# A change to a kernel

A Trainium2 kernel in raw Bass. Each change is traced through the code before it is run; then its result is given, and at the end why.

## The inputs

From the reference program:

~~~python
D_MODEL = 1024
BATCH = 1
SEQ = 128
DEPTH = 2
DEC_BATCH = 1
DEC_SEQ = 512
PAST_LEN = 128
GRID_W = 64
EPS = 1e-6
F_MIN = 1e-20
CHUNK = 64
H_A = 8
DK_A = 128
DV_A = D_MODEL // H_A
F_A = H_A * DK_A
DVT_A = H_A * DV_A
HGRN_IN = F_A + DVT_A + F_A + F_A + DVT_A
H_B = 4
DK_B = D_MODEL // 2 // H_B
DV_B = D_MODEL // H_B
KT_B = H_B * DK_B
DVT_B = H_B * DV_B
QKV_B = 2 * KT_B + DVT_B
GLA_RANK = 16
GATE_NORM = 16.0
CONV_K = 3
GLA_IN = QKV_B + DVT_B + 2 * GLA_RANK
P_HEADS = 8
N_KEYS = 128
N_EXPERTS = N_KEYS * N_KEYS
P_TOPK = 16
P_QDIM = 256
P_HALF = P_QDIM // 2
PEER_CHUNK = 128
N_A = (DEPTH + 1) // 2
N_B = DEPTH // 2
kernel_name = "hybrid_hgrn2_gla_peer_diffusion_step"
f32 = jnp.float32
_drawn_inputs = setup_inputs
def setup_inputs(seed: int = 0) -> dict:
    key = jax.random.key(seed)
    ks = jax.random.split(key, 26)
    nrm = lambda k, shape, s: jax.random.normal(k, shape, jnp.float32) * s
    return {
        "x_prompt": nrm(ks[0], (BATCH, SEQ, D_MODEL), 1.0),
        "x_sample": nrm(ks[1], (DEC_BATCH, DEC_SEQ, D_MODEL), 1.0),
        "state_hgrn": nrm(ks[2], (DEC_BATCH, N_A, 2, H_A, DK_A, DV_A), 0.5),
        "state_gla": nrm(ks[3], (DEC_BATCH, N_B, 2, H_B, DK_B, DV_B), 1.0),
        "c": nrm(ks[4], (DEC_BATCH, D_MODEL), 1.0),
        "c_ctx": nrm(ks[5], (D_MODEL,), 1.0),
        "ada_w": nrm(ks[6], (DEPTH, D_MODEL, 6 * D_MODEL), 0.5 * D_MODEL ** -0.5),
        "ada_b": nrm(ks[7], (DEPTH, 6 * D_MODEL), 0.02),
        "norm1_w": 1.0 + nrm(ks[8], (DEPTH, D_MODEL), 0.02),
        "norm2_w": 1.0 + nrm(ks[9], (DEPTH, D_MODEL), 0.02),
        "final_norm_w": 1.0 + nrm(ks[10], (D_MODEL,), 0.02),
        "hgrn_w_in": nrm(ks[11], (N_A, D_MODEL, HGRN_IN), D_MODEL ** -0.5),
        "hgrn_lb": nrm(ks[12], (N_A, 2, F_A), 0.5),
        "hgrn_gnorm_w": 1.0 + nrm(ks[13], (N_A, DV_A), 0.02),
        "hgrn_w_out": nrm(ks[14], (N_A, DVT_A, D_MODEL), DVT_A ** -0.5),
        "gla_w_in": nrm(ks[15], (N_B, D_MODEL, GLA_IN), D_MODEL ** -0.5),
        "gla_conv_w": nrm(ks[16], (N_B, CONV_K, CONV_K, QKV_B), 1.0 / CONV_K),
        "gla_w_gate": nrm(ks[17], (N_B, 2, GLA_RANK, KT_B), GLA_RANK ** -0.5),
        "gla_b_gate": nrm(ks[18], (N_B, 2, KT_B), 0.1),
        "gla_gnorm_w": 1.0 + nrm(ks[19], (N_B, DV_B), 0.02),
        "gla_w_out": nrm(ks[20], (N_B, DVT_B, D_MODEL), DVT_B ** -0.5),
        "peer_w_q": nrm(ks[21], (DEPTH, D_MODEL, P_HEADS * P_QDIM), D_MODEL ** -0.5),
        "peer_keys": nrm(ks[22], (DEPTH, P_HEADS, 2, N_KEYS, P_HALF), P_HALF ** -0.5),
        "peer_u": nrm(ks[23], (DEPTH, N_EXPERTS, D_MODEL), D_MODEL ** -0.5),
        "peer_v": nrm(ks[24], (DEPTH, N_EXPERTS, D_MODEL), 0.5),
    }
def setup_inputs(seed=0):
    import zlib
    import numpy as np
    out = dict(_drawn_inputs(seed))
    spreads = {}
    factors = {'state_hgrn': 8.0,
     'state_gla': 5.08,
     'norm2_w': 3.202,
     'final_norm_w': 2.923,
     'hgrn_gnorm_w': 5.205,
     'gla_gnorm_w': 8.0}
    for name, (base, spread) in spreads.items():
        noise = np.random.default_rng([zlib.crc32(name.encode()), seed]).standard_normal(out[name].shape)
        drawn = base * np.exp(spread * noise) if base else spread * noise
        out[name] = __import__('jax').numpy.asarray(drawn.astype(out[name].dtype))
    for name, factor in factors.items():
        out[name] = (out[name] * factor).astype(out[name].dtype)
    return out
~~~

## The kernel

This version passes the check below. Parts that the changes do not touch are left out, as marked.

~~~python
import numpy as np
from contextlib import ExitStack
import concourse.bass as bass
from concourse import mybir
F32 = mybir.dt.float32
F32R = mybir.dt.float32r
BF16 = mybir.dt.bfloat16
U32 = mybir.dt.uint32
I32 = mybir.dt.int32
ALU = mybir.AluOpType
ACT = mybir.ActivationFunctionType
AX = mybir.AxisListType
P = 128
D = 1024
DC = D // P
# ... lines 16 to 26 left out
DEPTH = 2
KEYS = 128
TOPK = 16
PH = 8
STORE = 64
TD = 384
TG = 2
# ... lines 34 to 38 left out
VEC = {}
def stage_semaphores(nc, stack, suffix):
    made = []
    def sem(name):
        made.append(nc.alloc_semaphore(f"{name}{suffix}"))
        return made[-1]
# ... lines 45 to 48 left out
    return sem
def alone(eng, passed):
    eng.sem_inc(passed, 1)
# ... lines 52 to 55 left out
class Mixer:
    def __init__(self, kind):
        self.gla = kind == "gla"
        self.heads = 4 if self.gla else 8
        self.dv = D // self.heads
# ... lines 61 to 71 left out
        self.turns = self.nch + self.extra
def build_program(nc, a, out, upto=99):
    x_sp = nc.dram_tensor("xT_spill", [P, DC, T], F32, kind="Internal").ap()
    og_sp = nc.dram_tensor("og_spill", [DC, P, T], F32, kind="Internal").ap()
    gates_dram = nc.dram_tensor("gates", [KEYS, P, TD], F32, kind="Internal").ap()
    ctx = ExitStack()
    with ctx:
        c = {}
        for name, shape, dt in [
# ... lines 81 to 87 stand in the diff
        x_saved = nc.alloc_semaphore("x_saved")
        setup(nc, a, c, x_sp, x_saved)
        if upto < 1:
            return
        for layer in range(DEPTH):
            mx = Mixer("gla" if layer % 2 else "hgrn")
            with nc.sbuf_tensor(f"h_hi{layer}", [P, DC, T], F32R) as h_hi, \
                    nc.sbuf_tensor(f"h_lo{layer}", [P, DC, T], F32R) as h_lo:
                mixer(nc, a, c, mx, h_hi, h_lo, og_sp, out, layer, x_saved)
# ... lines 97 to 99 left out
                with nc.sbuf_tensor(f"ctx_index{layer}", [P, TG * PH * TOPK], I32) as ctx_index, \
                        nc.sbuf_tensor(f"ctx_gate{layer}", [P, TG * PH * TOPK], F32) as ctx_gate:
                    with nc.sbuf_tensor(f"chosen{layer}", [P, 4, NT, PH, TOPK], F32) as chosen:
# ... lines 103 to 108 left out
def vec_rows(a):
    r = lambda ap: ap.rearrange("(n p) -> n p", p=P)
    return [
# ... lines 112 to 114 left out
        ("lb", a["hgrn_lb"].rearrange("o d (n p) -> (o d n) p", p=P), 16),
# ... lines 116 to 119 left out
        ("c_ctx", r(a["c_ctx"]), 8),
        ("pad", None, P - 83),
        ("ada_b", a["ada_b"].rearrange("l (n p) -> (l n) p", p=P), 96),
        ("conv8", a["gla_conv_w"].rearrange("o y x (n p) -> (o y x n) p", p=P)[P:P + 16, :], 16),
        ("pad2", None, 16),
        ("conv", a["gla_conv_w"].rearrange("o y x (n p) -> (o y x n) p", p=P)[0:P, :], P),
    ]
def setup(nc, a, c, x_sp, x_saved):
# ... lines 128 to 134 stand in the diff
        rows = sb("param_rows", [P, 3, P])
        xin = sb("xin", [P, NT, D])
        ada = [sb(f"ada{i}", [P, DC, NB]) for i in range(4)]
# ... lines 138 to 145 stand in the diff
        xorf = sb("xorf", [P, P])
        low = sb("low", [P, P])
        l0 = sb("l0", [P, 16])
        l1 = sb("l1", [P, 16])
        pt = [s.enter_context(nc.psum_tensor(f"pt{i}", [P, 4, P], F32)) for i in range(2)]
        mod_row = [sb(f"mod_row{i}", [P, NB]) for i in range(2)]
        sq = [sb(f"sq{i}", [P, T]) for i in range(2)]
        pc = [s.enter_context(nc.psum_tensor(f"pc{i}", [P, NB // P, 2], F32)) for i in range(2)]
        pa = [s.enter_context(nc.psum_tensor(f"pa{i}", [P, 512], F32)) for i in range(2)]
        rows_in, x_in, consts, tr, ev, vecs, cready = (sem(n) for n in
            ("rows_in", "x_in", "consts", "tr", "ev", "vecs", "cready"))
        ada_in = [sem(f"ada_in{i}") for i in range(4)]
        ada_mm, row_out, row_turned, mod_done, iot, sig, rows_z, squared, gathered = (sem(n) for n in
            ("ada_mm", "row_out", "row_turned", "mod_done", "iot", "sig", "rows_z", "squared", "gathered"))
        ada_hi_done, ada_lo_done = sem("ada_hi_done"), sem("ada_lo_done")
        col = 0
        loads = []
        for name, view, n in vec_rows(a):
            VEC[name] = col
# ... lines 165 to 170 left out
        def _(sp):
# ... lines 172 to 174 left out
            for n in range(NALL):
                if n >= 4:
                    sp.wait_ge(ada_lo_done, n - 3)
                w = a["ada_w"][n // NBL].rearrange("(k p) n -> p k n", p=P)
                sp.dma_start(ada[n % 4][:, :, :], w[:, :, n % NBL * NB:(n % NBL + 1) * NB]).then_inc(ada_in[n % 4], 16)
# ... lines 180 to 182 left out
        def _(pool):
# ... lines 184 to 188 left out
            pool.memset(c["ones_d"][:, :], 1.0 / D)
# ... lines 190 to 192 left out
            pool.memset(fold[:, :], 0.0)
            pool.drain()
            pool.affine_select(out=fold[:, :], in_=fold[:, :], compare_op=ALU.not_equal,
                               fill=1.0, base=0, pattern=[[-1, 2]], channel_multiplier=1)
            pool.drain()
            pool.affine_select(out=fold[:, :], in_=fold[:, :], compare_op=ALU.not_equal,
# ... lines 199 to 204 left out
            for k in range(1, DC):
                pool.wait_ge(squared, k + 1)
                pool.tensor_tensor(c["acc"][:, :], c["acc"][:, :], sq[k % 2][:, :], ALU.add)
                pool.drain().then_inc(gathered, 1)
        @block.scalar
        def _(act):
# ... lines 211 to 214 left out
            act.activation(c["ident_r"][:, :], c["ident"][:, :], ACT.Copy)
            for g in range(3 + 10):
                act.wait_ge(tr, g + 1)
                if g < 3:
                    act.activation(c["vec"][:, g * P:(g + 1) * P], pt[g % 2][:, 0, :], ACT.Copy).then_inc(ev, 1)
                else:
                    q = g - 3
                    t, k = q // 2, 4 * (q % 2)
                    act.activation(xT[:, k:k + 4, t * P:(t + 1) * P], pt[g % 2][:, :, :], ACT.Copy).then_inc(ev, 1)
        @block.vector
        def _(dve):
# ... lines 226 to 231 left out
            for l, m in enumerate(LEVELS[3:]):
                nc.vector.tensor_scalar(low[:, :], xorf[:, :], float(m), None, ALU.is_ge)
                dve.drain()
                nc.vector.scalar_tensor_tensor(c["level_mask"][:, 1 + l, :], xorf[:, :], float(2 * m), low[:, :],
# ... lines 236 to 239 left out
            lbr = c["vec"][:, VEC["lb"]:VEC["lb"] + 16]
# ... lines 241 to 247 left out
            nc.vector.tensor_sub(c["lb"][:, :], l1[:, :], l1[:, :])
            dve.drain()
            nc.vector.tensor_scalar(c["oml"][:, :], c["lb"][:, :], -1.0, 1.0, ALU.mult, ALU.add)
            dve.wait_ge(sig, 1)
            for v, name in ((0, "c"), (1, "c_ctx")):
                nc.vector.tensor_mul(cs[:, v, :], sg[:, v, :], c["vec"][:, VEC[name]:VEC[name] + DC])
            dve.drain()
            for v in range(2):
                nc.vector.tensor_copy(cs4[:, :, v], cs[:, v, :])
            dve.drain()
            for v in range(2):
                nc.vector.tensor_sub(cs4[:, :, 2 + v], cs[:, v, :], cs4[:, :, v].bitcast(F32))
            dve.drain().then_inc(cready, 1)
            NCB = NB // P
            def add_bias(n):
                l, at = n // NBL, n % NBL * NCB
                bias = c["vec"][:, VEC["ada_b"] + 48 * l + at:VEC["ada_b"] + 48 * l + at + NCB]
                dve.wait_ge(row_turned, n + 1)
                nc.vector.tensor_tensor(c["mod"][:, l, at:at + NCB, :], pc[n % 2][:, :, :],
                                        bias.unsqueeze(2).to_broadcast([P, NCB, 2]), ALU.add).then_inc(mod_done, 1)
            for n in range(NALL):
                dve.wait_ge(ada_hi_done, n + 1)
                if n >= 2:
                    dve.wait_ge(ada_mm, n - 1)
                nc.vector.tensor_sub(ada_lo[n % 2][:, :, :], ada[n % 4][:, :, :], ada_hi[n % 2][:, :, :].bitcast(F32)) \
                    .then_inc(ada_lo_done, 1)
                if n >= 2:
                    add_bias(n - 2)
            add_bias(NALL - 2)
# ... lines 277 to 279 left out
        def _(act):
# ... lines 281 to 287 left out
            def split(n):
                act.wait_ge(ada_in[n % 4], n // 4 * 16 + 16)
                if n >= 2:
                    act.wait_ge(ada_mm, n - 1)
                act.activation(ada_hi[n % 2][:, :, :], ada[n % 4][:, :, :], ACT.Copy).then_inc(ada_hi_done, 1)
# ... lines 293 to 297 left out
            for n in range(NALL):
# ... lines 299 to 302 left out
                act.wait_ge(ada_mm, n + 1)
                if n >= 2:
                    act.wait_ge(row_turned, n - 1)
                act.activation(mod_row[n % 2][0:4, :], pa[n % 2][0:4, :], ACT.Copy).then_inc(row_out, 1)
        @block.tensor
        def _(pe):
# ... lines 309 to 325 left out
            def turn(n):
                pe.wait_ge(row_out, n + 1)
                if n >= 2:
                    pe.wait_ge(mod_done, n - 1)
# ... lines 330 to 332 left out
                last.then_inc(row_turned, 1)
            for n in range(NALL):
                if n >= 2:
                    pe.wait_ge(row_out, n - 1)
                for w, done in ((0, ada_hi_done), (1, ada_lo_done)):
                    pe.wait_ge(done, n + 1)
                    part = (ada_hi, ada_lo)[w][n % 2]
# ... lines 340 to 342 left out
                last.then_inc(ada_mm, 1)
# ... lines 344 to 346 left out
class Norm:
    def __init__(self, nc, c, h_hi, h_lo, layer, which, sem, y, rows, spread_s, spread_c):
        self.nc, self.c, self.h_hi, self.h_lo, self.layer = nc, c, h_hi, h_lo, layer
# ... lines 350 to 355 left out
        self.summed, self.inverted, self.rooted, self.spread_done, self.y_done, self.hi_done, self.lo_done = (
            sem(n) for n in ("n_summed", "n_inverted", "n_rooted", "n_spread_done", "n_y_done", "n_hi_done",
# ... lines 358 to 372 left out
    def high(self, act, k):
        act.wait_ge(self.y_done, k + 1)
        for v, cols in parts():
            last = act.activation(self.h_hi[:, k, cols], self.y[k % 3][:, cols], ACT.Identity,
                                  bias=self.c["mod"][:, self.layer, self.sh + k, v:v + 1])
        last.then_inc(self.hi_done, 1)
    def vector(self, dve):
# ... lines 380 to 386 left out
            nc.vector.scalar_tensor_tensor(c["scale_w"][:, :, v], c["mod"][:, self.layer, self.sc:self.sc + DC, v], 1.0,
                                           c["vec"][:, self.w0:self.w0 + DC], ALU.add, ALU.mult)
# ... lines 389 to 397 left out
        def low(k):
            dve.wait_ge(self.hi_done, k + 1)
            for v, cols in parts():
                last = nc.vector.scalar_tensor_tensor(self.h_lo[:, k, cols], self.y[k % 3][:, cols],
                                                      c["mod"][:, self.layer, self.sh + k, v:v + 1],
                                                      self.h_hi[:, k, cols].bitcast(F32), ALU.add, ALU.subtract)
            last.then_inc(self.lo_done, 1)
# ... lines 405 to 424 left out
def mixer(nc, a, c, mx, h_hi, h_lo, og_sp, out, layer, x_saved):
# ... lines 426 to 441 left out
    with ExitStack() as s:
        sb = lambda n, sh, dt=F32: s.enter_context(nc.sbuf_tensor(f"{n}_{tag}", sh, dt))
        sem = stage_semaphores(nc, s, f"_{tag}")
        ps = lambda n, sh: s.enter_context(nc.psum_tensor(f"{n}_{tag}", sh, F32))
        w_raw = [sb(f"w_raw{i}", [P, DC, P]) for i in range(2)]
        w_hi = [sb(f"w_hi{i}", [P, DC, P], F32R) for i in range(2)]
        w_lo = [sb(f"w_lo{i}", [P, DC, P], F32R) for i in range(2)]
# ... lines 449 to 467 left out
        (w_hi_done, w_lo_done, proj, copied, f_ready, ln_done, b_ready, pool_diff, e_ready, exp_done, qk_ready,
         ex_ready, turned, turned_out, kv, s_done, att, masked, o_done, o_out, s_in, s_out, og_done, og_out) = (
            sem(n) for n in ("w_hi_done", "w_lo_done", "proj", "copied", "f_ready", "ln_done", "b_ready",
# ... lines 471 to 473 left out
        weighted, dve_diff, sig_done, q_sig_done, sp_passed, act_passed = (sem(n) for n in
            ("weighted", "dve_diff", "sig_done", "q_sig_done", "sp_passed", "act_passed"))
        w_loaded = [sem(f"w_loaded{i}") for i in range(2)]
        if mx.gla:
            wg = sb("wg", [P, 2, P])
            lowT = sb("lowT", [P, T])
            wg_in, wg_zero, conv_done, v_ready = (sem(n) for n in ("wg_in", "wg_zero", "conv_done", "v_ready"))
        block = s.enter_context(nc.Block())
        nm = Norm(nc, c, h_hi, h_lo, layer, 0, sem, [ex[:, 0, i, :] for i in range(3)], pO[:, 1, 0:NT], pX[:, :, :],
                  pO[:, 0, :])
        PRE = 1 if mx.gla else 0
# ... lines 485 to 489 left out
        def loaded_value(h, j):
            b = j % 2
            low = PRE if b == 0 else 0
# ... lines 493 to 524 left out
        def _(sp):
            def load(h, j):
                if split_free(h, j) is not None:
                    sp.wait_ge(w_lo_done, split_free(h, j))
# ... lines 529 to 531 left out
            def load_gates(h):
                for d in range(2):
                    sp.dma_start(wg[96 + 16 * d:112 + 16 * d, d, :],
                                 a["gla_w_gate"][0, d][:, bass.ds(h * P, P)]).then_inc(wg_in, 16)
            def head(h, final):
# ... lines 537 to 539 left out
                sp.dma_start(S[:, 0, 0, :], s0[0][bass.ds(h, 1)].rearrange("o p v -> p (o v)")).then_inc(s_in, 16)
                sp.dma_start(S[:, 1, 3, :], s0[1][bass.ds(h, 1)].rearrange("o p v -> p (o v)")).then_inc(s_in, 16)
# ... lines 542 to 549 left out
                sp.dma_start(og_sp[bass.ds(h * NV, NV)].rearrange("n p t -> p n t"), og[:, :, :]).then_inc(og_out, 16)
# ... lines 551 to 557 left out
            sp.sem_inc(s_out, 32)
            sp.sem_inc(og_out, 16)
            if mx.gla:
                sp.dma_start(w_raw[0][:, :, :], w_in[:, :, 3104 - P:3104]).then_inc(w_loaded[0], 16)
# ... lines 562 to 573 left out
        def _(pool):
            def lo(h, j):
                pool.wait_ge(w_hi_done, chunks_done(h, j))
                b = j % 2
                pool.tensor_tensor(w_lo[b][:, :, :], w_raw[b][:, :, :], w_hi[b][:, :, :].bitcast(F32),
                                   ALU.subtract).then_inc(w_lo_done, 1)
# ... lines 580 to 592 left out
            if mx.gla:
                pool.memset(wg[:, :, :], 0.0)
                pool.drain().then_inc(wg_zero, 1)
                pool.wait_ge(w_hi_done, 1)
                pool.tensor_tensor(w_lo[0][:, :, :], w_raw[0][:, :, :], w_hi[0][:, :, :].bitcast(F32),
                                   ALU.subtract).then_inc(w_lo_done, 1)
# ... lines 599 to 606 left out
        def _(act):
            def hi(h, j):
                b = j % 2
                act.wait_ge(w_loaded[b], loaded_value(h, j))
                if used(h, j) is not None:
                    act.wait_ge(proj, used(h, j))
                act.activation(w_hi[b][:, :, :], w_raw[b][:, :, :], ACT.Copy).then_inc(w_hi_done, 1)
# ... lines 614 to 672 left out
            def turned_copies(h):
                for g in range(NG):
                    n = min(8, NTR - 8 * g)
                    act.wait_ge(turned, h * NG + (g + 1))
                    act.activation(tt[:, 8 * g:8 * g + n, :], pA[g % 2][:, 0:n, :], ACT.Copy).then_inc(turned_out, 1)
# ... lines 678 to 686 left out
            def head(h, final):
# ... lines 688 to 734 left out
                for t in range(NT):
                    act.wait_ge(o_done, h * NT + (1 + t + 1))
                    act.activation(oT[:, bass.ds(h * NV, NV), t * P:(t + 1) * P],
                                   pO[:, 0:NV, :], ACT.Copy).then_inc(o_out, 1)
                    if t == 2 and not final:
                        log_f(h + 1)
            act.sem_inc(o_out, 1)
            nm.root(act)
            if mx.gla:
                act.wait_ge(w_loaded[0], 16)
                act.activation(w_hi[0][:, :, :], w_raw[0][:, :, :], ACT.Copy).then_inc(w_hi_done, 1)
# ... lines 746 to 752 left out
            if mx.gla:
                for i, cols in halves():
                    act.wait_ge(proj, i + 1)
                    act.activation(lowT[:, cols], pp[i][:, 0:HALF], ACT.Copy).then_inc(copied, 1)
# ... lines 757 to 766 left out
        def _(dve):
# ... lines 768 to 807 left out
            dve.sem_inc(masked, 1)
            def decay_step(h, n):
# ... lines 810 to 817 left out
                if n == 0:
                    dve.wait_ge(sig_done, h + 1)
                    for d in range(2):
                        oml = c["oml"][:, bass.ds(h + 8 * d, 1)]
                        nc.vector.tensor_scalar(t2[:, d, :], g2[:, d, :], oml, c["lb"][:, bass.ds(h + 8 * d, 1)],
                                                ALU.mult, ALU.add)
# ... lines 824 to 926 left out
        def _(pe):
            pe.sem_inc(o_done, 1)
# ... lines 929 to 931 left out
            def project(h, j):
                pe.wait_ge(w_lo_done, chunks_done(h, j))
                for i, cols in halves():
                    free(h, j, i)
                    split_product(nc, pp[i][:, 0:HALF], w_hi[j % 2], w_lo[j % 2], h_hi, h_lo, cols).then_inc(proj, 1)
# ... lines 937 to 1008 left out
            pe.wait_ge(w_lo_done, 1)
# ... lines 1010 to 1016 left out
def mix_out(nc, a, c, mx, h_hi, h_lo, og_sp, x_sp, layer):
    NV, H = mx.nv, mx.heads
    AHEAD = 2
# ... lines 1020 to 1022 left out
    with ExitStack() as s:
        sb = lambda n, sh, dt=F32: s.enter_context(nc.sbuf_tensor(f"{n}_mo{layer}", sh, dt))
        sem = stage_semaphores(nc, s, f"_mo{layer}")
        ps = lambda n, sh: s.enter_context(nc.psum_tensor(f"{n}_mo{layer}", sh, F32))
# ... lines 1027 to 1031 left out
        w_raw = [sb(f"w_raw{i}", [P, DC, P]) for i in range(AHEAD)]
        w_hi = [sb(f"w_hi{i}", [P, DC, P], F32R) for i in range(AHEAD)]
        w_lo = [sb(f"w_lo{i}", [P, DC, P], F32R) for i in range(AHEAD)]
# ... lines 1035 to 1037 left out
        (sq_act, sq_dve, summed, inverted, rooted, spread_done, sig_done, gate_done, y_done, hi_done,
         lo_done, w_hi_done, w_lo_done, proj, added, x_ready, squared) = (sem(n) for n in (
            "sq_act", "sq_dve", "summed", "inverted", "rooted", "spread_done", "sig_done", "gate_done",
            "y_done", "hi_done", "lo_done", "w_hi_done", "w_lo_done", "proj", "added", "x_ready", "squared"))
        x_in = sem("x_in")
        og_in = [sem(f"og_in{i}") for i in range(4)]
        w_loaded = [sem(f"w_loaded{i}") for i in range(AHEAD)]
# ... lines 1045 to 1047 left out
        def _(sp):
            def weights(j):
                sp.dma_start(w_raw[j % AHEAD][:, :, :], w_out[:, :, j * P:(j + 1) * P]).then_inc(w_loaded[j % AHEAD], 16)
# ... lines 1051 to 1058 left out
            for j in range(AHEAD, DC):
                sp.wait_ge(w_lo_done, j - AHEAD + 1)
                weights(j)
        @block.gpsimd
        def _(pool):
            def low(j):
                pool.wait_ge(w_hi_done, j + 1)
                if j >= AHEAD:
                    pool.wait_ge(proj, 2 * (j - AHEAD) + 2)
                pool.tensor_tensor(w_lo[j % AHEAD][:, :, :], w_raw[j % AHEAD][:, :, :],
                                   w_hi[j % AHEAD][:, :, :].bitcast(F32), ALU.subtract).then_inc(w_lo_done, 1)
# ... lines 1070 to 1077 left out
        def _(act):
            def high(j):
# ... lines 1080 to 1082 left out
                act.activation(w_hi[j % AHEAD][:, :, :], w_raw[j % AHEAD][:, :, :], ACT.Copy).then_inc(w_hi_done, 1)
# ... lines 1084 to 1093 left out
            for k in range(DC):
                act.wait_ge(y_done, k + 1)
                act.activation(h_hi[:, k, :], y[k % 3][:, :], ACT.Copy).then_inc(hi_done, 1)
# ... lines 1097 to 1105 left out
        def _(pe):
# ... lines 1107 to 1114 left out
            def spread(g):
                for t in range(NT):
                    dst = spread_s[g % 2][:, t, :] if t < NT - 1 else spread_c[g % 2][:, :]
                    last = nc.tensor.matmul(dst, inv[:, g * NT + t:g * NT + t + 1].to_broadcast([P, P]),
                                            c["ident"][:, :], start=True, stop=True)
                last.then_inc(spread_done, 1)
            def terms(j, k, i, cols):
                b = j % AHEAD
                for w, x_ in ((w_hi[b], h_hi), (w_hi[b], h_lo), (w_lo[b], h_hi)):
                    last = nc.tensor.matmul(pp[b][i][:, 0:HALF], w[:, k, :], x_[:, k, cols],
                                            start=(k == 0 and w is w_hi[b] and x_ is h_hi),
                                            stop=(k == DC - 1 and w is w_lo[b]))
# ... lines 1127 to 1132 left out
            for k in range(DC):
                pe.wait_ge(lo_done, k + 1)
                for j in range(AHEAD):
                    if k == 0:
                        pe.wait_ge(w_lo_done, j + 1)
# ... lines 1138 to 1143 left out
            for j in range(AHEAD, DC):
                pe.wait_ge(w_lo_done, j + 1)
# ... lines 1146 to 1151 left out
        def _(dve):
            def gated(k):
                dve.wait_ge(gate_done, k + 1)
                nc.vector.scalar_tensor_tensor(oT[:, k, :], oT[:, k, :], c["vec"][:, gw + k % NV:gw + k % NV + 1],
# ... lines 1156 to 1163 left out
            def low(k):
                dve.wait_ge(hi_done, k + 1)
                nc.vector.tensor_sub(h_lo[:, k, :], y[k % 3][:, :], h_hi[:, k, :].bitcast(F32)).then_inc(lo_done, 1)
# ... lines 1167 to 1173 left out
            nc.vector.tensor_scalar(inv, rows, float(D / mx.dv), EPS, ALU.mult, ALU.add)
# ... lines 1175 to 1177 left out
            for k in range(DC):
# ... lines 1179 to 1181 left out
                low(k)
# ... lines 1183 to 1188 left out
            for k in range(DC):
                for i in range(2):
                    dve.wait_ge(proj, 2 * k + i + 1)
                    src = pp[k % AHEAD][i]
                    for v, c0, c1 in ((0, 0, HALF),) if i == 0 else ((0, HALF, TS), (1, TS, T)):
                        last = nc.vector.scalar_tensor_tensor(c["x"][:, k, c0:c1], src[:, c0 - i * HALF:c1 - i * HALF],
                                                              c["mod"][:, layer, k + 16, v:v + 1], x[:, k, c0:c1],
                                                              ALU.mult, ALU.add)
# ... lines 1197 to 1203 left out
def retrieve(nc, a, c, h_hi, h_lo, chosen, layer):
# ... lines 1205 to 1208 left out
    with ExitStack() as s:
        sb = lambda n, sh, dt=F32: s.enter_context(nc.sbuf_tensor(f"{n}_re{layer}", sh, dt))
        sem = stage_semaphores(nc, s, f"_re{layer}")
        ps = lambda n, sh: s.enter_context(nc.psum_tensor(f"{n}_re{layer}", sh, F32))
        w_raw = [sb(f"w_raw{i}", [P, DC, P]) for i in range(2)]
        w_hi = [sb(f"w_hi{i}", [P, DC, P], F32R) for i in range(2)]
        w_lo = [sb(f"w_lo{i}", [P, DC, P], F32R) for i in range(2)]
# ... lines 1216 to 1223 left out
        ctop = sb("ctop", [P, NT, TOPK])
        cpos = sb("cpos", [P, NT, TOPK], U32)
        pq = [ps(f"pq{i}", [P, 512]) for i in range(2)]
        pk = ps("pk", [P, P])
        pS = [ps(f"pS{i}", [P, 8, P]) for i in range(2)]
        y = [sb(f"y{i}", [P, T]) for i in range(3)]
        w_hi_done, w_lo_done, proj, q_out, k_turned, k_out, scored, read = (sem(n) for n in
            ("w_hi_done", "w_lo_done", "proj", "q_out", "k_turned", "k_out", "scored", "read"))
# ... lines 1232 to 1237 stand in the diff
        def _(sp):
            with sp.Fori(0, PH) as h:
                for b in range(2):
                    sp.wait_ge(w_lo_done, h * 2 + (b + 1))
                    sp.dma_start(w_raw[b][:, :, :], w_q[:, :, bass.ds(h * (2 * P) + b * P, P)]) \
                        .then_inc(w_loaded[b], 16)
# ... lines 1244 to 1257 stand in the diff
            act.sem_inc(q_out, 2)
            def hi(h, b):
                act.wait_ge(w_loaded[b], h * 16 + 16)
                act.wait_ge(proj, h * 4 + (2 * b + 2))
                act.activation(w_hi[b][:, :, :], w_raw[b][:, :, :], ACT.Copy).then_inc(w_hi_done, 1)
            def copies(h, b):
                act.wait_ge(scored, h * 2 + (b + 1))
                act.wait_ge(k_turned, h * 2 + (2 + b + 1))
                act.activation(kT[b][:, :], pk[:, :], ACT.Copy).then_inc(k_out, 1)
# ... lines 1267 to 1284 stand in the diff
            pe.sem_inc(k_turned, 2)
            pe.sem_inc(scored, 2)
            def project(h, b):
                pe.wait_ge(k_loaded[b], h * 16 + 16)
                pe.wait_ge(k_out, h * 2 + (1 + b))
                nc.tensor.transpose(pk[:, :], kraw[b][:, :], c["ident"][:, :]).then_inc(k_turned, 1)
                pe.wait_ge(w_lo_done, h * 2 + (2 + b + 1))
                for i, cols in halves():
                    pe.wait_ge(q_out, h * 4 + (1 + 2 * b + i))
                    split_product(nc, pq[i][:, 0:HALF], w_hi[b], w_lo[b], h_hi, h_lo, cols).then_inc(proj, 1)
            def scores(h, b):
                pe.wait_ge(q_out, h * 4 + (2 + 2 * b + 2))
                pe.wait_ge(k_out, h * 2 + (1 + b + 1))
                pe.wait_ge(read, h * 2 + (b + 1))
                for t in range(NT):
                    last = nc.tensor.matmul(pS[b][:, t, :], qT[b][:, t * P:(t + 1) * P], kT[b][:, :],
                                            start=True, stop=True)
                last.then_inc(scored, 1)
            nm.tensor(pe)
            pe.wait_ge(k_loaded[0], 16)
# ... lines 1305 to 1318 stand in the diff
                for t in range(NT):
                    nc.vector.max(top_[:, t, 0:8], values(t))
                dve.drain()
                for t in range(NT):
                    nc.vector.max_index(idx_[:, t, 0:8], top_[:, t, 0:8], values(t))
                    nc.vector.match_replace(left[:, t, :], top_[:, t, 0:8], values(t), LOWEST)
                dve.drain()
                for t in range(NT):
                    nc.vector.max(top_[:, t, 8:16], left[:, t, :])
# ... lines 1328 to 1331 left out
            dve.sem_inc(read, 2)
            with dve.Fori(0, PH) as h:
# ... lines 1334 to 1338 left out
                for rows, n, at in ((slice(0, 4), 16, 0), (slice(4, 8), 4, 64), (slice(8, 16), 1, 80)):
                    r = rows.stop - rows.start
                    first = top[:, 0, :, rows].unsqueeze(3).to_broadcast([P, NT, r, n])
                    second = top[:, 1, :, 0:n].unsqueeze(2).to_broadcast([P, NT, r, n])
                    nc.vector.tensor_tensor(cand[:, :, at:at + r * n].rearrange("p t (r n) -> p t r n", n=n),
                                            first, second, ALU.add)
                for f, b in ((2, 0), (3, 1)):
                    nc.vector.tensor_copy(chosen[:, f, :, bass.ds(h, 1), :].rearrange("p t o k -> p t (o k)"), idx[:, b])
                dve.drain()
                best16(lambda t: cand[:, t, :], crest, ctop, cpos)
                dve.drain()
# ... lines 1350 to 1355 stand in the diff
    BY_POOL = 4
    NL_T = TD // P
    PER = TD // UNIT
    PER_STORE = STORE // UNIT
    LOOK = 2 * TOPK
    with ExitStack() as s:
        sb = lambda n, sh, dt=F32: s.enter_context(nc.sbuf_tensor(f"{n}_ro{layer}", sh, dt))
        sem = stage_semaphores(nc, s, f"_ro{layer}")
        ps = lambda n, sh: s.enter_context(nc.psum_tensor(f"{n}_ro{layer}", sh, F32))
        ALLC = [P, NT, PH, TOPK]
        stage = [sb(f"stage{i}", [P, KEYS, STORE]) for i in range(2)]
        e = sb("e", ALLC)
        esum = sb("esum", [P, NT, PH])
        shared = sb("shared", [P, 4 * NT * PH * TOPK])
        s4, s2, posf, m = (shared[:, i * NT * PH * TOPK:(i + 1) * NT * PH * TOPK]
                           .rearrange("p (t h k) -> p t h k", h=PH, k=TOPK) for i in range(4))
# ... lines 1372 to 1385 left out
        pg = [ps(f"pg{i}", [P, UNIT, P]) for i in range(2)]
        bb = [ps(f"bb{i}", [P, 512]) for i in range(2)]
        fo = [ps(f"fo{i}", [P, 512]) for i in range(2)]
        iot, iota_up, sub_done, exp_done, ranked, gated, tr, tr_out, spread, taken, collected, found_out, keyed = (
            sem(n) for n in ("iot", "iota_up", "sub_done", "exp_done", "ranked", "gated", "tr", "tr_out", "spread",
                             "taken", "collected", "found_out", "keyed"))
        first_hot, second_hot, weighed, mm, staged = (sem(n) for n in
            ("first_hot", "second_hot", "weighed", "mm", "staged"))
        stored = [sem(f"stored{i}") for i in range(2)]
# ... lines 1395 to 1397 left out
        def hots(dst, l, i, b):
            index = found[:, l, bass.ds(i * (RING * UNIT) + b * UNIT, UNIT)]
            return nc.vector.tensor_tensor(dst[:, :, :], iota_ps.unsqueeze(1).to_broadcast([P, UNIT, P]),
                                           index.unsqueeze(2).to_broadcast([P, UNIT, P]), ALU.is_equal)
        @block.gpsimd
        def _(pool):
            pool.iota(iota128[:, :], [[1, P]], base=0, channel_multiplier=0, allow_small_or_imprecise_dtypes=True)
            pool.drain().then_inc(iot, 1)
            if BY_POOL:
                pool.wait_ge(tr_out, 7)
                with pool.Fori(0, PER // RING) as i:
                    for b in range(BY_POOL):
                        pool.wait_ge(first_hot, i * RING + (b + 1))
                        gate = gateT[:, bass.ds(i * (RING * UNIT) + b * UNIT, UNIT)]
                        pool.tensor_tensor(first[b][:, :, :], first[b][:, :, :],
                                           gate.unsqueeze(2).to_broadcast([P, UNIT, P]), ALU.mult).then_inc(weighed, 1)
        @block.vector
        def _(dve):
            pos = chosen[:, 1].bitcast(U32)
            f = lambda x: x[:, :, :, :].rearrange("p t h k -> p (t h k)")
            nc.vector.tensor_tensor(e[:, :, :, :], chosen[:, 0], chosen[:, 0, :, :, 0:1].to_broadcast(ALLC), ALU.subtract)
# ... lines 1419 to 1423 left out
            nc.vector.scalar_tensor_tensor(f(m), f(s2), 12.0, f(s4), ALU.subtract, ALU.max)
            dve.drain()
            nc.vector.scalar_tensor_tensor(f(m), f(posf), 72.0, f(m), ALU.subtract, ALU.max)
            dve.drain().then_inc(ranked, 1)
            nc.vector.tensor_scalar(e2v(s4), f(m), 4.0, 48.0, ALU.mult, ALU.add)
# ... lines 1429 to 1431 left out
            nc.vector.scalar_tensor_tensor(e2v(s4), f(m), 72.0, e2v(s4), ALU.add, ALU.min)
# ... lines 1433 to 1436 left out
            nc.vector.tensor_reduce(esum[:, :, :], e[:, :, :, :], AX.X, ALU.add)
# ... lines 1438 to 1440 left out
            nc.vector.tensor_mul(gt[:, :, :, :], e[:, :, :, :], esum[:, :, :].unsqueeze(3).to_broadcast(ALLC))
# ... lines 1442 to 1457 left out
            with dve.Fori(0, PER // RING) as i:
                for b in range(RING):
# ... lines 1460 to 1462 left out
                    else:
                        for u in range(UNIT):
                            token = bass.ds(i * (RING * UNIT) + (b * UNIT + u), 1)
# ... lines 1466 to 1472 left out
            nc.vector.tensor_scalar(row_key[:, :], fo[0][:, 0:TG * P], float(KEYS), float(layer * KEYS * KEYS),
                                    ALU.mult, ALU.add)
# ... lines 1475 to 1483 left out
        def _(pe):
            pe.sem_inc(mm, RING)
# ... lines 1486 to 1549 left out
        def _(act):
            act.sem_inc(staged, 2)
# ... lines 1552 to 1556 left out
            act.activation(iota_ps, iota128[:, :], ACT.Copy).then_inc(iota_up, 1)
            act.wait_ge(sub_done, 1)
            act.activation(e[:, :, :, :], e[:, :, :, :], ACT.Exp).then_inc(exp_done, 1)
            for l in range(2):
                act.wait_ge(tr, l + 1)
                act.activation(keyT[:, l, 0:TD].rearrange("p (t n) -> p t n", n=P), pg[0][:, 4 * l:4 * l + NL_T, :],
                               ACT.Copy).then_inc(tr_out, 1)
# ... lines 1564 to 1566 left out
            for l in range(2):
                act.wait_ge(tr, 4 + l)
                act.activation(rankT[:, l, 0:TD].rearrange("p (t n) -> p t n", n=P), pg[1][:, 4 * l:4 * l + NL_T, :],
                               ACT.Copy).then_inc(tr_out, 1)
# ... lines 1571 to 1579 left out
            for l in range(2):
                act.wait_ge(collected, TOPK * (l + 1))
                act.activation(found[:, l, :], fo[l][:, 0:TD], ACT.Copy).then_inc(found_out, 1)
            for n in range(TD // STORE):
# ... lines 1584 to 1586 left out
                with act.Fori(0, PER_STORE // 2) as i:
                    for b in range(2):
                        act.wait_ge(mm, i * 2 + (RING + n * PER_STORE + b + 1))
                        act.activation(stage[half][:, :, bass.ds(i * (2 * UNIT) + b * UNIT, UNIT)],
                                       pg[b][:, :, :].rearrange("p t i -> p i t"), ACT.Copy).then_inc(staged, 1)
# ... lines 1592 to 1601 left out
def experts(nc, a, c, h_hi, h_lo, x_sp, gates_dram, ctx_index, ctx_gate, layer, x_saved):
    NE = KEYS
    NC = PH * TOPK
    NI = NE // 2
    HALF_D = D // 2
    NB = TD // P * 2
    u_tab = a["peer_u"][layer].rearrange("(n p) d -> n p d", p=P)
    v_tab = a["peer_v"][layer].rearrange("(n p) d -> n p d", p=P)
    with ExitStack() as s:
        sb = lambda n, sh, dt=F32: s.enter_context(nc.sbuf_tensor(f"{n}_ex{layer}", sh, dt))
        sem = stage_semaphores(nc, s, f"_ex{layer}")
        ps = lambda n, sh: s.enter_context(nc.psum_tensor(f"{n}_ex{layer}", sh, F32))
# ... lines 1614 to 1632 left out
        py = [ps(f"py{i}", [P, HALF_D]) for i in range(NB)]
        turned_a, turned, hi_a, hi_b, lo_a, lo_b, dotted, gelu_done = (sem(n) for n in
            ("turned_a", "turned", "hi_a", "hi_b", "lo_a", "lo_b", "dotted", "gelu_done"))
        coef_done, c_hi_done, c_lo_done, v_hi_done, v_lo_done, v_mm = (sem(n) for n in
            ("coef_done", "c_hi_done", "c_lo_done", "v_hi_done", "v_lo_done", "v_mm"))
        squared, gathered, x_added, h_turned, h_read, row_free, rows_dotted, rows_gelu, rows_done, y_act, y_dve, y_turned = (
            sem(n) for n in ("squared", "gathered", "x_added", "h_turned", "h_read", "row_free", "rows_dotted",
                             "rows_gelu", "rows_done", "y_act", "y_dve", "y_turned"))
        row_in = [sem(f"row_in{i}") for i in range(RING)]
        u_in, v_in, g_in = ([sem(f"{n}{i}") for i in range(2)] for n in ("u_in", "v_in", "g_in"))
# ... lines 1643 to 1656 left out
        def _(sp):
            with sp.Fori(0, NI) as i:
                for b in range(2):
                    n = i * 2 + b
                    sp.wait_ge(turned, n + 1)
                    sp.dma_start(u_raw[b][:, :], u_tab[bass.ds(n, 1)].rearrange("o p d -> (o p) d")).then_inc(u_in[b], 16)
                    sp.wait_ge(v_lo_done, n + 1)
                    sp.dma_start(v_raw[b][:, :], v_tab[bass.ds(n, 1)].rearrange("o p d -> (o p) d")).then_inc(v_in[b], 16)
# ... lines 1665 to 1671 left out
        def _(pool):
            for m in range(2 * TG * NC):
                if m >= RING:
                    pool.wait_ge(row_free, m - RING + 1)
                at = m % (TG * NC)
# ... lines 1677 to 1680 left out
            for k in range(1, DC):
# ... lines 1682 to 1684 left out
                pool.tensor_tensor(c["acc"][:, :], c["acc"][:, :], rows[k % 2][:, 0:T], ALU.add).then_inc(gathered, 1)
        @block.scalar
        def _(act):
            def turn_hi(n, b, part):
                act.wait_ge((turned_a, turned)[part], n + (1, 1 + BEFORE)[part])
                act.activation(uT_hi[b][:, 4 * part:4 * part + 4, :], pT[:, :, :], ACT.Copy) \
                    .then_inc((hi_a, hi_b)[part], 1)
            def step(n, b, i, last):
                act.wait_ge(v_in[b], i * 16 + 16)
                act.wait_ge(v_mm, n + 1)
                act.activation(v_hi[b][:, :], v_raw[b][:, :], ACT.Copy).then_inc(v_hi_done, 1)
# ... lines 1696 to 1701 left out
                act.activation(c_hi[b][:, :], coef[b][:, :], ACT.Copy).then_inc(c_hi_done, 1)
# ... lines 1703 to 1710 left out
            for n in range(2 * TG):
                act.wait_ge(h_turned, n + 1)
                act.activation(h_row[n // 2][:, n % 2 * HALF_D:(n % 2 + 1) * HALF_D], py[n][:, :], ACT.Copy).then_inc(h_read, 1)
# ... lines 1714 to 1717 left out
            for t, i in ((0, 0), (1, 0), (0, 1)):
                act.activation(y[t][:, i * HALF_D:(i + 1) * HALF_D], py[2 * t + i][:, :], ACT.Copy).then_inc(y_act, 1)
# ... lines 1720 to 1725 left out
        def _(dve):
            dve.sem_inc(coef_done, BEFORE)
            dve.sem_inc(c_lo_done, BEFORE)
            dve.sem_inc(v_lo_done, BEFORE)
# ... lines 1730 to 1732 left out
            def turn_lo(n, b, part):
                dve.wait_ge((hi_a, hi_b)[part], n + 1)
                at = slice(4 * part, 4 * part + 4)
                nc.vector.tensor_sub(uT_lo[b][:, at, :], pT[:, :, :], uT_hi[b][:, at, :].bitcast(F32)) \
                    .then_inc((lo_a, lo_b)[part], 1)
            def gathered(i, j, of_v):
# ... lines 1739 to 1742 left out
                if of_v:
                    nc.vector.scalar_tensor_tensor(row_acc[g][:, :], rows[j][:, :], factor[:, j:j + 1],
                                                   row_acc[g][:, :], ALU.mult, ALU.add).then_inc(row_free, 1)
                else:
                    nc.vector.tensor_tensor_reduce(rows[j][:, :], rows[j][:, :], h_row[g][:, :], 1.0, 0.0,
                                                   ALU.mult, ALU.add, accum_out=dots[:, j:j + 1]).then_inc(row_free, 1)
# ... lines 1749 to 1794 left out
                    nc.vector.scalar_tensor_tensor(xT[:, k, cols], src, c["mod"][:, layer, 40 + k, v:v + 1],
                                                   xT[:, k, cols], ALU.mult, ALU.add)
                dve.drain().then_inc(x_added, 1)
        @block.tensor
        def _(pe):
            pe.sem_inc(turned, BEFORE)
            pe.sem_inc(v_mm, BEFORE)
# ... lines 1802 to 1809 left out
            def turn(n, b, part, i):
# ... lines 1811 to 1818 left out
                last_.then_inc((turned_a, turned)[part], 1)
# ... lines 1820 to 1880 left out
def finish(nc, c, out):
    with ExitStack() as s:
        sb = lambda n, sh, dt=F32: s.enter_context(nc.sbuf_tensor(f"{n}_fi", sh, dt))
        sem = stage_semaphores(nc, s, f"_fi")
        ps = lambda n, sh: s.enter_context(nc.psum_tensor(f"{n}_fi", sh, F32))
# ... lines 1886 to 1889 left out
        weighed, summed, inverted, rooted, tr, out_a, out_d, stored = (sem(n) for n in
# ... lines 1891 to 1924 left out
        def _(dve):
            def weigh(k):
                w = VEC["final"] + k
                nc.vector.tensor_scalar(x[:, k, :], x[:, k, :], c["vec"][:, w:w + 1], None, ALU.mult).then_inc(weighed, 1)
# ... lines 1929 to 1959 left out
~~~

## The check

Each version is built for the chip and then run in the instruction-level simulator with its race detector on. The run must end, and the outputs must be finite and agree with the reference within bounds. A version can fail by a data race, a semaphore race, a deadlock, NaN or inf, wrong values, a read of memory that it has not written, or a refusal by the build. The simulator fills memory that was never written with NaN and refuses most reads of bytes that still belong to an earlier tile.

## Change 1, to the kernel above

~~~diff
--- before.py
+++ after.py
@@ -81,7 +81,8 @@
             ("ident", [P, P], F32), ("ones_d", [P, P], F32), ("ones_h", [P, P], F32),
             ("level_mask", [P, NM, P], BF16), ("scan_f", [P, T], BF16), ("scan_b", [P, T], BF16),
             ("vec", [P, 3 * P], F32), ("mod", [P, DEPTH, 48, 2], F32), ("one", [P, 1], F32),
-            ("scale_w", [P, DC, 2], F32), ("ident_r", [P, P], F32R), ("lb", [P, 16], F32), ("oml", [P, 16], F32),
+            ("scale_w", [P, DC, 2], F32), ("ident_r", [P, P], F32R),
+            ("cs4", [P, DC, 4], F32R), ("fold", [P, 2], F32), ("lb", [P, 16], F32), ("oml", [P, 16], F32),
             ("x", [P, DC, T], F32), ("acc", [P, T], F32), ("inv", [P, PH * NT], F32),
         ]:
             c[name] = ctx.enter_context(nc.sbuf_tensor(name, shape, dt))
@@ -128,7 +129,7 @@
     xT = c["x"]
     NB = 512
     NBL = 6 * D // NB
-    NALL = DEPTH * NBL
+    NALL = NBL
     with ExitStack() as s:
         sb = lambda n, sh, dt=F32: s.enter_context(nc.sbuf_tensor(n, sh, dt))
         sem = stage_semaphores(nc, s, "")
@@ -138,8 +139,7 @@
         ada_lo = [sb(f"ada_lo{i}", [P, DC, NB], F32R) for i in range(2)]
         ada_hi = [sb(f"ada_hi{i}", [P, DC, NB], F32R) for i in range(2)]
         cs = sb("cs", [P, 2, DC])
-        cs4 = sb("cs4", [P, DC, 4], F32R)
-        fold = sb("fold", [P, 2])
+        cs4, fold = c["cs4"], c["fold"]
         sg = sb("sg", [P, 2, DC])
         it_p = sb("it_p", [P, P], I32)
         it_f = sb("it_f", [P, P], I32)
@@ -1232,6 +1232,21 @@
         w_loaded = [sem(f"w_loaded{i}") for i in range(2)]
         k_loaded = [sem(f"k_loaded{i}") for i in range(2)]
         dve_passed = sem("dve_passed")
+        later = layer + 1 < DEPTH
+        AW = 6 * D // (2 * PH)
+        if later:
+            ada_w = a["ada_w"][layer + 1].rearrange("(k p) n -> p k n", p=P)
+            ada = [sb(f"ada{i}", [P, DC, AW]) for i in range(2)]
+            ada_hi = sb("ada_hi", [P, DC, AW], F32R)
+            ada_lo = sb("ada_lo", [P, DC, AW], F32R)
+            mod_row = sb("mod_row", [P, AW])
+            mod_raw = sb("mod_raw", [P, 48, 2])
+            pm = ps("pm", [P, 512])
+            ada_in = [sem(f"ada_in{i}") for i in range(2)]
+            ada_hi_done, ada_lo_done, ada_mm, row_out, row_turned, mod_done = (sem(n) for n in
+                ("ada_hi_done", "ada_lo_done", "ada_mm", "row_out", "row_turned", "mod_done"))
+        def turned_row():
+            return pm[:, AW:AW + 2 * AW // P].rearrange("p (i v) -> p i v", v=2)
         nm = Norm(nc, c, h_hi, h_lo, layer, 1, sem, y, pS[0][:, 0, 0:NT], pS[1][:, 0:4, :], pS[1][:, 4, :])
         block = s.enter_context(nc.Block())
         @block.sync
@@ -1244,14 +1259,32 @@
                     sp.wait_ge(k_turned, h * 2 + (b + 1))
                     sp.dma_start(kraw[b][:, :], keys[bass.ds(h, 1), b].rearrange("o n k -> (o n) k")) \
                         .then_inc(k_loaded[b], 16)
+                    if later:
+                        sp.wait_ge(ada_lo_done, h * 2 + (b + 1))
+                        sp.dma_start(ada[b][:, :, :], ada_w[:, :, bass.ds(h * (2 * AW) + b * AW, AW)]) \
+                            .then_inc(ada_in[b], 16)
         @block.gpsimd
         def _(pool):
             pool.sem_inc(w_lo_done, 2)
-            with pool.Fori(0, PH) as h:
+            if later:
+                pool.sem_inc(ada_lo_done, 2)
+            def low(h, b):
+                pool.wait_ge(w_hi_done, h * 2 + (b + 1))
+                pool.tensor_tensor(w_lo[b][:, :, :], w_raw[b][:, :, :], w_hi[b][:, :, :].bitcast(F32),
+                                   ALU.subtract).then_inc(w_lo_done, 1)
+            def ada_low(h, b):
+                if later:
+                    pool.wait_ge(ada_hi_done, h * 2 + (b + 1))
+                    pool.tensor_tensor(ada_lo[:, :, :], ada[b][:, :, :], ada_hi[:, :, :].bitcast(F32),
+                                       ALU.subtract).then_inc(ada_lo_done, 1)
+            low(0, 0)
+            low(0, 1)
+            ada_low(0, 0)
+            with pool.Fori(0, PH - 1) as h:
                 for b in range(2):
-                    pool.wait_ge(w_hi_done, h * 2 + (b + 1))
-                    pool.tensor_tensor(w_lo[b][:, :, :], w_raw[b][:, :, :], w_hi[b][:, :, :].bitcast(F32),
-                                       ALU.subtract).then_inc(w_lo_done, 1)
+                    low(h + 1, b)
+                    ada_low(h + b, 1 - b)
+            ada_low(PH - 1, 1)
         @block.scalar
         def _(act):
             act.sem_inc(k_out, 1)
@@ -1267,18 +1300,52 @@
                 for i, cols in halves():
                     act.wait_ge(proj, h * 4 + (4 + 2 * b + i + 1))
                     act.activation(qT[b][:, cols], pq[i][:, 0:HALF], ACT.Copy).then_inc(q_out, 1)
+            def ada_high(h, b):
+                if later:
+                    act.wait_ge(ada_in[b], h * 16 + 16)
+                    if not (isinstance(h, int) and h == 0 and b == 0):
+                        act.wait_ge(ada_mm, h * 2 + b)
+                    act.activation(ada_hi[:, :, :], ada[b][:, :, :], ACT.Copy).then_inc(ada_hi_done, 1)
+            def row(h, b):
+                if later:
+                    act.wait_ge(ada_mm, h * 2 + (b + 1))
+                    act.activation(mod_row[0:4, :], pm[0:4, 0:AW], ACT.Copy).then_inc(row_out, 1)
             nm.root(act)
             hi(0, 0)
             for k in range(DC):
                 nm.high(act, k)
                 if k == 2:
                     hi(0, 1)
-            with act.Fori(0, PH - 1) as h:
+            def turned_copy(h, b):
+                if later:
+                    act.wait_ge(row_turned, h * 2 + (b + 1))
+                    n = AW // P
+                    act.activation(mod_raw[:, bass.ds(h * (2 * n) + b * n, n), :], turned_row(), ACT.Copy).then_inc(mod_done, 1)
+            def halfway(h, b):
+                copies(h, b)
+                hi(h + 1, b)
+                if b == 1:
+                    turned_copy(h, 0)
+                elif not (isinstance(h, int) and h == 0):
+                    turned_copy(h - 1, 1)
+                row(h, b)
+                ada_high(h + b, 1 - b)
+            if later:
+                act.sem_inc(mod_done, 1)
+            ada_high(0, 0)
+            halfway(0, 0)
+            halfway(0, 1)
+            with act.Fori(1, PH - 1) as h:
                 for b in range(2):
-                    copies(h, b)
-                    hi(h + 1, b)
+                    halfway(h, b)
             copies(PH - 1, 0)
+            turned_copy(PH - 2, 1)
+            row(PH - 1, 0)
+            ada_high(PH - 1, 1)
             copies(PH - 1, 1)
+            turned_copy(PH - 1, 0)
+            row(PH - 1, 1)
+            turned_copy(PH - 1, 1)
         @block.tensor
         def _(pe):
             pe.sem_inc(proj, 4)
@@ -1305,14 +1372,39 @@
             nc.tensor.transpose(pk[:, :], kraw[0][:, :], c["ident"][:, :]).then_inc(k_turned, 1)
             pe.wait_ge(w_lo_done, 3)
             first_product(nc, pe, nm, pq, w_hi[0], w_lo[0], proj)
+            def modulation(h, b):
+                if later:
+                    pe.wait_ge(ada_lo_done, h * 2 + (2 + b + 1))
+                    if not (isinstance(h, int) and h == 0 and b == 0):
+                        pe.wait_ge(mod_done, h * 2 + b)
+                    for w, part in enumerate((ada_hi, ada_lo)):
+                        for k in range(DC):
+                            last = nc.tensor.matmul(pm[0:4, 0:AW], c["cs4"][:, k, :], part[:, k, :],
+                                                    start=(w == 0 and k == 0), stop=(w == 1 and k == DC - 1))
+                    last.then_inc(ada_mm, 1)
+            def turn_row(h, b):
+                if later:
+                    pe.wait_ge(row_out, h * 2 + (b + 1))
+                    for i in range(AW // P):
+                        last = nc.tensor.matmul(turned_row()[:, i, :], mod_row[0:4, i * P:(i + 1) * P], c["fold"][0:4, :],
+                                                start=True, stop=True)
+                    last.then_inc(row_turned, 1)
+            modulation(0, 0)
             with pe.Fori(0, PH - 1) as h:
                 project(h, 1)
+                modulation(h, 1)
+                turn_row(h, 0)
                 scores(h, 0)
                 project(h + 1, 0)
+                modulation(h + 1, 0)
+                turn_row(h, 1)
                 scores(h, 1)
             project(PH - 1, 1)
+            modulation(PH - 1, 1)
+            turn_row(PH - 1, 0)
             scores(PH - 1, 0)
             scores(PH - 1, 1)
+            turn_row(PH - 1, 1)
         @block.vector
         def _(dve):
             def best16(values, left, top_, idx_):
@@ -1350,6 +1442,12 @@
                 nc.vector.tensor_copy(chosen[:, 0, :, bass.ds(h, 1), :].rearrange("p t o k -> p t (o k)"), ctop[:, :, :])
                 nc.vector.tensor_copy(chosen[:, 1, :, bass.ds(h, 1), :].rearrange("p t o k -> p t (o k)").bitcast(U32),
                                       cpos[:, :, :])
+            if later:
+                dve.wait_ge(mod_done, 2 * PH + 1)
+                bias = c["vec"][:, VEC["ada_b"] + 48 * (layer + 1):VEC["ada_b"] + 48 * (layer + 2)]
+                nc.vector.tensor_tensor(c["mod"][:, layer + 1, :, :], mod_raw[:, :, :],
+                                        bias.unsqueeze(2).to_broadcast([P, 48, 2]), ALU.add)
+                dve.drain()
 def route(nc, c, chosen, gates_dram, ctx_index, ctx_gate, layer):
     UNIT = 8
     RING = 4
~~~

### Trace

1. Hunks, in the diff's order.
- H1: `cs4` [P,8,4] F32R and `fold` [P,2] move into the persistent set `c`.
- H2: `NALL = NBL` = 6144/512 = 12; setup fills only `c["mod"][:, 0]`.
- H3: setup takes `cs4`, `fold` from `c`.
- H4: `retrieve`, layer 0 only: AW = 6144/16 = 384; SBUF `ada[0..1]`, `ada_hi`, `ada_lo` [P,8,384], `mod_row`, `mod_raw`; PSUM `pm` [P,512]; eight semaphores; `turned_row()` = `pm[:, 384:390]`.
- H5: SP loads `ada[b]`; Pool gains `ada_low` and a peeled loop.
- H6: ACT gains `ada_high`, `row`, `turned_copy`.
- H7: PE gains `modulation`, `turn_row`.
- H8: DVE adds the bias into `c["mod"][:, layer+1]`.

2. Setup and values. With NALL = 12, `l = n // NBL` is always 0. `mod[:, 1]` is written by H8 in `retrieve` of layer 0, before the layer-1 mixer reads it. With n = 2h+b from 0 to 15, `bass.ds(h*768 + b*384, 384)` ends at 6144, and the `mod_raw` rows `h*6 + b*3` cover 0..47 in the same chunk order as setup's `at`. `cs4` and `fold` are written in setup. The indices agree.

3. PSUM space. `pq` takes 2 banks, `pk` 1, and each `pS` is 8×128×4 = 4 KiB, so 4 banks together. That is 7; `pm` makes 8, which fits. SBUF grows by 4×12 KiB + 1.5 KiB + 384 B; the other allocations are left out, so no total can be formed.

4. `ada[b]` reload. `ada_lo_done` starts at 2 and `ada_low` n raises it to n+3. SP waits `h*2+(b+1)` = n+1, which means `ada_low(n-2)` is complete, and that followed `ada_high(n-2)`. Both readers of the slot are finished. Pool's order is (0,0), then per trip (h,1), (h+1,0), then (7,1): n = 0..15 in sequence.

5. Single `ada_hi`, `ada_lo`. `ada_high` n waits `ada_mm >= n`, so modulation n−1 has read both. Has `ada_low(n-1)` finished reading `ada_hi`? Modulation n−1 waited `ada_lo_done >= n+2`, which is that completion. `ada_low` n follows `ada_high` n and so overwrites `ada_lo` after modulation n−1. Closed by that chain.

6. Order on the two engines. ACT issues AH0; C0, hi, R0, AH1; C1, hi, T0, R1, AH2; C2, hi, T1, R2, AH3; and so on (C `copies`, R `row`, T `turned_copy`, AH `ada_high`). The tail is C14, T13, R14, AH15, C15, T14, R15, T15. PE issues M0; P1, M1, TR0, S0; P2, M2, TR1, S1; and so on; the tail is P15, M15, TR14, S14, S15, TR15. `mod_done` starts at 1 and T_n raises it to n+2, ending at 17 = `2*PH+1`, the DVE wait.

7. Deadlock test. M_n waits `mod_done >= n`, which is T_{n−2} complete for n ≥ 2; M1 needs only the preset 1.
- M2 needs T0. T0 needs TR0, earlier on PE, and sits behind C1, which needs P1 and `scored >= 2` (preset), and `hi(1,1)`, which needs `proj >= 8`. The preset 4, P0 and P1 give 8. Weights n=3 on SP sit behind `ada` load 2 (needs `ada_low(0)`) and `k_turned >= 3`, both early.
- P2 needs `low(1,0)` from `hi(1,0)`, issued before R0, and `q_out >= 5` from C1's first copy. C1 is behind R0 (needs M0) and AH1 (needs M0).
- T1 is behind C2, which needs `scored >= 3` (S0, before P2) and P2. T1 needs TR1, which follows M2, which needs AH2, which precedes C2.
- Pool `ada_low(0,1)` precedes `low(1,1)`, needed by P3 only; AH1 is early.
- In the tail TR15 needs R15, behind T14 (TR14 earlier) and M15. No cycle appears.

8. Can M_n overwrite `pm[0:4, 0:384]` before `row` n−1 has read it? M_n waits `ada_lo_done >= n+3`, so `ada_low` n is complete, so AH_n is complete. On ACT, R_{n−1} is issued directly before AH_n. No wait on `row_out` precedes M_n: M1 comes before TR0's `pe.wait_ge(row_out, 1)`. The order rests on R0 finishing its read before AH1, a later ACT instruction, completes. The Trainium skill, "PSUM — Partial Sum Buffer", states that the ScalarE queue is strict FIFO. AH1 is a 3072-element activation started after R0, so its completion increment follows R0's read in the same in-order datapath. For n ≥ 2 the same holds. This closes through AH's completion, not through R's own semaphore.

9. Bank sharing in `pm`, PE write against ACT read. The same page states that two engines on one bank and quadrant at once collide, even on disjoint columns. PE writes `pm` in M_n (quadrant 0, columns 0..383) and TR_n (all quadrants, columns 384..389). ACT reads it in R_n and T_n.
- M_n against T_{n−2}: closed by `mod_done >= n`.
- M_n against T_{n−1}: T_{n−1} waits `row_turned >= n`, TR_{n−1}, issued after M_n; matmuls complete in program order.
- M_{n+1} against T_{n−1}: wait `mod_done >= n+1`, exactly T_{n−1}.
- TR_{n−1} against T_{n−2}: M_n's wait precedes it on PE.
- TR_{n−1} against R_n: R_n waits `ada_mm >= n+1`, M_n, which comes before TR_{n−1}. On ACT, T_{n−1} is issued before R_n and waits `row_turned >= n`. For n = 1: `halfway(0,1)` runs `turned_copy(0,0)` and then `row(0,1)`. In the tail T13 precedes R14 and T14 precedes R15. So R_n starts after TR_{n−1}.
- TR_n against R_n: `row_out >= n+1`.
- TR15 against T14: `row_out >= 16` is R15's completion, and T14 was issued before R15; the same in-order argument as step 8.

10. Accumulation bits. TR uses `start=True` and clears the bank's bits. M's 16 matmuls are contiguous on PE with `start` on the first, and no TR falls inside a group. The sums are intact; clearing bits leaves M_n's data for R_n.

11. Single `mod_row`. R_n overwrites it after TR_{n−1} read it: T_{n−1}'s wait on `row_turned >= n` stands before R_n. TR_{n−1} reads it after `row_out >= n`. Closed.

12. Semaphores and operands. `act.sem_inc(mod_done, 1)` comes before every T on ACT, and M1's wait for 1 cannot be met by T0, which follows M1. `pool.sem_inc(ada_lo_done, 2)` precedes Pool's increments. Each `ada_in[b]` has one DMA in flight, waited at `h*16+16`. In `Fori(1, PH-1)`, `turned_copy(h-1, 1)` gives the wait 2h and rows 6h−3, never negative. Pool touches SBUF only and writes F32R as `low` does. The DVE add has two SBUF inputs from partition 0. TR has K=4, M=128, N=2 in fp32; setup's own turn matmul is left out. M has a [128,4] F32R stationary operand and 384 F32R columns, within one bank.

13. Weighing. No certain fault is found: counts match, no cycle exists, PSUM fills exactly 8 banks. The riskiest new access is M_n writing `pm[0:4, 0:AW]` after `row` n−1, closed only by `pe.wait_ge(ada_lo_done, h * 2 + (2 + b + 1))` through `ada_high`, issued after `row` on ACT. A race report there, or an SBUF shortage from about 50 KiB more, remains possible. The forecast is a pass.

Verdict before the run: it passes the check (chance of passing: 62 in 100).

### Result

The version passed the check. It also gave the right result on a Trainium2 chip.

## Why change 1 passed

A near version was refused by the build:

~~~text
ValueError: I-3425 (InstTensorTensor): ins[0], tensor 'pm_re0', is in PSUM, which the Pool engine (nc.gpsimd) cannot read or write, and the compiler refuses it. Issue this instruction on nc.vector or nc.scalar, or give it a tensor in SBUF
  line 104, in build_program: retrieve(nc, a, c, h_hi, h_lo, chosen, layer)
  line 1265, in retrieve: @block.gpsimd
  line 1294, in _: add_bias(h, b)
  line 1285, in add_bias: pool.tensor_tensor(c["mod"][:, layer + 1, bass.ds(h * (2 * n) + at, n), :], turned_row(),
~~~

From that version to this one (the hunks that bear on the fault; one other is left out):

~~~diff
--- before.py
+++ after.py
@@ -1241,4 +1241,5 @@
             ada_lo = sb("ada_lo", [P, DC, AW], F32R)
             mod_row = sb("mod_row", [P, AW])
+            mod_raw = sb("mod_raw", [P, 48, 2])
             pm = ps("pm", [P, 512])
             ada_in = [sem(f"ada_in{i}") for i in range(2)]
@@ -1278,11 +1278,4 @@
                     pool.tensor_tensor(ada_lo[:, :, :], ada[b][:, :, :], ada_hi[:, :, :].bitcast(F32),
                                        ALU.subtract).then_inc(ada_lo_done, 1)
-            def add_bias(h, b):
-                if later:
-                    pool.wait_ge(row_turned, h * 2 + (b + 1))
-                    at, n = 3 * b, AW // P
-                    bias = c["vec"][:, bass.ds(h * (2 * n) + (VEC["ada_b"] + 48 * (layer + 1) + at), n)]
-                    pool.tensor_tensor(c["mod"][:, layer + 1, bass.ds(h * (2 * n) + at, n), :], turned_row(),
-                                       bias.unsqueeze(2).to_broadcast([P, n, 2]), ALU.add).then_inc(mod_done, 1)
             low(0, 0)
             low(0, 1)
@@ -1292,10 +1285,5 @@
                     low(h + 1, b)
                     ada_low(h + b, 1 - b)
-                    add_bias(h, b)
             ada_low(PH - 1, 1)
-            add_bias(PH - 1, 0)
-            add_bias(PH - 1, 1)
-            if later:
-                pool.drain()
         @block.scalar
         def _(act):
@@ -1322,5 +1310,4 @@
                 if later:
                     act.wait_ge(ada_mm, h * 2 + (b + 1))
-                    act.wait_ge(row_turned, h * 2 + b)
                     act.activation(mod_row[0:4, :], pm[0:4, 0:AW], ACT.Copy).then_inc(row_out, 1)
             nm.root(act)
@@ -1330,16 +1317,34 @@
                 if k == 2:
                     hi(0, 1)
+            def turned_copy(h, b):
+                if later:
+                    act.wait_ge(row_turned, h * 2 + (b + 1))
+                    n = AW // P
+                    act.activation(mod_raw[:, bass.ds(h * (2 * n) + b * n, n), :], turned_row(), ACT.Copy).then_inc(mod_done, 1)
+            def halfway(h, b):
+                copies(h, b)
+                hi(h + 1, b)
+                if b == 1:
+                    turned_copy(h, 0)
+                elif not (isinstance(h, int) and h == 0):
+                    turned_copy(h - 1, 1)
+                row(h, b)
+                ada_high(h + b, 1 - b)
+            if later:
+                act.sem_inc(mod_done, 1)
             ada_high(0, 0)
-            with act.Fori(0, PH - 1) as h:
+            halfway(0, 0)
+            halfway(0, 1)
+            with act.Fori(1, PH - 1) as h:
                 for b in range(2):
-                    copies(h, b)
-                    hi(h + 1, b)
-                    row(h, b)
-                    ada_high(h + b, 1 - b)
+                    halfway(h, b)
             copies(PH - 1, 0)
+            turned_copy(PH - 2, 1)
             row(PH - 1, 0)
             ada_high(PH - 1, 1)
             copies(PH - 1, 1)
+            turned_copy(PH - 1, 0)
             row(PH - 1, 1)
+            turned_copy(PH - 1, 1)
         @block.tensor
         def _(pe):
@@ -1438,4 +1443,10 @@
                 nc.vector.tensor_copy(chosen[:, 1, :, bass.ds(h, 1), :].rearrange("p t o k -> p t (o k)").bitcast(U32),
                                       cpos[:, :, :])
+            if later:
+                dve.wait_ge(mod_done, 2 * PH + 1)
+                bias = c["vec"][:, VEC["ada_b"] + 48 * (layer + 1):VEC["ada_b"] + 48 * (layer + 2)]
+                nc.vector.tensor_tensor(c["mod"][:, layer + 1, :, :], mod_raw[:, :, :],
+                                        bias.unsqueeze(2).to_broadcast([P, 48, 2]), ALU.add)
+                dve.drain()
 def route(nc, c, chosen, gates_dram, ctx_index, ctx_gate, layer):
     UNIT = 8
~~~

The easiest break is reading `turned_row()`, which is `pm[:, 384:390]` in PSUM. In the near version, `add_bias` did this on Pool: `pool.tensor_tensor(c["mod"][...], turned_row(), ...)`. The build refused I-3425 because `pm_re0` is in PSUM. The rule is that GpSimd cannot read or write PSUM. The message states it, and the Trainium skill, "PSUM — Partial Sum Buffer", agrees.

The passing version reads the bank on ScalarE: `turned_copy` copies it into the SBUF tile `mod_raw`. VectorE then adds the bias once, after `dve.wait_ge(mod_done, 2 * PH + 1)`; 17 is the preset 1 plus 16 copies. Pool keeps only `low` and `ada_low`, whose operands are all in SBUF.

`row` lost `act.wait_ge(row_turned, h * 2 + b)`. The same value is now awaited by `turned_copy` of the previous block, issued ahead of `row` on ScalarE. That wait protects `mod_row` and keeps `row`'s read of `pm` apart from `turn_row`'s write. No version with neither wait is shown.

`modulation` n overwrites `pm[0:4, 0:AW]` with no wait on `row_out` for block n−1. It waits `ada_lo_done >= n+3`, which follows `ada_high` n, issued right after `row` n−1. The race detector accepted this order, and the chip's result was right.

The trace in hindsight. Step 12, "Pool touches SBUF only", covers the near version's fault; steps 8, 9 and 11 close the ordering on `pm` and `mod_row`.

Step 7 is false in "`low(1,1)`, needed by P3 only". It raises `w_lo_done` to 6, which SP's weight load at h=2, b=1 also awaits, and `ada_low(1,0)`, needed by M2, queues behind it. No cycle follows. Step 8's "No wait on `row_out` precedes M_n" is false as written for n ≥ 2: TR_{n−2}'s wait for `row_out >= n-1` comes earlier on PE, though it covers only R_{n−2}. Step 3's SBUF sum omits the 136 B per partition of `cs4` and `fold`, which now stay allocated during `retrieve`.

Step 8 and the TR15 line of step 9 inferred ScalarE completion order from a strict FIFO queue. Steps 2, 3 and 7 rested on left-out lines: stage boundaries, allocations, and the `proj` increments of `first_product`. The result settles space and the race report.

To carry over. When work that consumes a matmul result moves between engines, check each operand's memory: a PSUM tile can be read only by ScalarE or VectorE, never by Pool. If a wait is dropped in the move, find the earlier instruction on that engine that waits for the same value.
